# A change to a kernel

A Trainium2 kernel in Tile. Each change is traced through the code before it is run; then its result is given, and at the end why.

## The inputs

From the reference program:

~~~python
D_MODEL = 1024
BATCH = 1
SEQ = 1024
DEPTH = 1
DEC_BATCH = 8
DEC_SEQ = 16
PAST_LEN = 512
CHUNK = 64
N_HEADS = 8
HEAD_DIM = 64
ATTN_WIDTH = N_HEADS * HEAD_DIM
POOL_WINDOWS = (2, 4, 8, 16)
N_POOL_GROUPS = len(POOL_WINDOWS)
POOL_WIDTH = D_MODEL // 2
POOL_GROUP = POOL_WIDTH // N_POOL_GROUPS
POOL_STATE = max(POOL_WINDOWS) - 1
D_FF = 2816
CONV_WIDTH = 3
Q_BLOCK = 128
EPS = 1e-6
IN_WIDTH = 3 * ATTN_WIDTH + POOL_WIDTH + 2 * D_MODEL
kernel_name = "stick_breaking_pool_hybrid_stream_step"
_drawn_inputs = setup_inputs
def setup_inputs(seed: int = 0) -> dict:
    key = jax.random.key(seed)
    ks = jax.random.split(key, 24)
    f32 = jnp.float32
    nrm = lambda k, shape, scale: jax.random.normal(k, shape, f32) * scale
    return {
        "x_prompt": nrm(ks[0], (BATCH, SEQ, D_MODEL), 1.0),
        "x_sample": nrm(ks[1], (DEC_BATCH, DEC_SEQ, D_MODEL), 1.0),
        "cache_k": nrm(ks[2], (DEPTH, DEC_BATCH, PAST_LEN, N_HEADS, HEAD_DIM), 1.0),
        "cache_v": nrm(ks[3], (DEPTH, DEC_BATCH, PAST_LEN, N_HEADS, HEAD_DIM), 1.0),
        "state_pool": nrm(ks[4], (DEPTH, DEC_BATCH, POOL_STATE, POOL_WIDTH), 1.0),
        "state_conv": nrm(ks[5], (DEPTH, DEC_BATCH, CONV_WIDTH - 1, 2 * D_FF), 1.0),
        "norm_mix": 1.0 + nrm(ks[6], (DEPTH, D_MODEL), 0.02),
        "w_in": nrm(ks[7], (DEPTH, D_MODEL, IN_WIDTH), D_MODEL ** -0.5),
        "w_a": nrm(ks[8], (DEPTH, ATTN_WIDTH, D_MODEL), ATTN_WIDTH ** -0.5),
        "w_b": nrm(ks[9], (DEPTH, POOL_WIDTH, D_MODEL), POOL_WIDTH ** -0.5),
        "pool_w": nrm(ks[10], (DEPTH, N_POOL_GROUPS, POOL_GROUP, POOL_GROUP), POOL_GROUP ** -0.5),
        "pool_scale": 1.0 + nrm(ks[11], (DEPTH, POOL_WIDTH), 0.02),
        "w_o": nrm(ks[12], (DEPTH, D_MODEL, D_MODEL), D_MODEL ** -0.5),
        "norm_ffn": 1.0 + nrm(ks[13], (DEPTH, D_MODEL), 0.02),
        "w_up": nrm(ks[14], (DEPTH, D_MODEL, 2 * D_FF), D_MODEL ** -0.5),
        "conv_w": nrm(ks[15], (DEPTH, CONV_WIDTH, 2 * D_FF), CONV_WIDTH ** -0.5),
        "conv_b": nrm(ks[16], (DEPTH, 2 * D_FF), 0.01),
        "w_down": nrm(ks[17], (DEPTH, D_FF, D_MODEL), D_FF ** -0.5),
        "norm_final": 1.0 + nrm(ks[18], (D_MODEL,), 0.02),
    }
def setup_inputs(seed=0):
    import zlib
    import numpy as np
    out = dict(_drawn_inputs(seed))
    spreads = {}
    factors = {'norm_mix': 2.73,
     'pool_scale': 5.954,
     'norm_ffn': 7.404,
     'conv_b': 28.674,
     'norm_final': 24.298,
     'cache_k': 3.725}
    for name, (base, spread) in spreads.items():
        noise = np.random.default_rng([zlib.crc32(name.encode()), seed]).standard_normal(out[name].shape)
        drawn = base * np.exp(spread * noise) if base else spread * noise
        out[name] = __import__('jax').numpy.asarray(drawn.astype(out[name].dtype))
    for name, factor in factors.items():
        out[name] = (out[name] * factor).astype(out[name].dtype)
    return out
~~~

## The kernel

This version passes the check below. Parts that the changes do not touch are left out, as marked.

~~~python
from contextlib import ExitStack
import concourse.bass as bass
import concourse.tile as tile
from concourse import mybir
from concourse.masks import make_identity
from concourse._compat import with_exitstack
F32 = mybir.dt.float32
F32R = mybir.dt.float32r
BF16 = mybir.dt.bfloat16
AF = mybir.ActivationFunctionType
ALU = mybir.AluOpType
PSUM = bass.MemoryType.PSUM
DRAM = bass.MemoryType.DRAM
P = 128
D = 1024
SEQ = 1024
NB = 8
NS = 16
PAST = 512
HD = 64
AW = 512
DFF = 2816
NU = DFF // P
POOLW = (2, 4, 8, 16)
PST = 15
T = P + SEQ
NT = T // P
KD = D // P
CH = 384
NCH = T // CH
EPS = 1e-6
BIG = -(2.0 ** 100)
SCALE = HD ** -0.5
# ... lines 34 to 42 left out
):
# ... lines 44 to 49 left out
    def f32(ap):
        return ap.bitcast(F32)
    def mk_pool(name, side=None, space=None, stack=ctx):
        kw = dict(name=name, bufs=1)
        if space is not None:
            kw["space"] = space
        if side is not None:
            kw["side"] = side
        if space != DRAM:
            kw["reuse_waits"] = "tile"
        return stack.enter_context(tc.tile_pool(**kw))
    dram = mk_pool("dram", space=DRAM)
    cp = mk_pool("consts", "left")
    wp = mk_pool("weights", "left")
    sp_tb = [dram.tile([P, T], F32, name=f"sp_tb{c}") for c in range(KD)]
    sp_ga = [dram.tile([P, T], F32, name=f"sp_ga{c}") for c in range(KD)]
    sp_at = [dram.tile([P, SEQ], F32, name=f"sp_at{c}") for c in range(4)]
    ident = cp.tile([P, P], F32, name="ident")
# ... lines 68 to 97 stand in the diff
    w_in3 = w_in2.rearrange("(k p) c -> p k c", p=P)
    w_a3 = w_a[0].rearrange("(k p) c -> p k c", p=P)
# ... lines 100 to 107 stand in the diff
        pe.matmul(ps, lhsT=ll, rhs=rh, start=False, stop=stop)
    xp2 = x_prompt[0]
    xs3 = x_sample.rearrange("b t d -> t b d")
    def load_rows(dst, t, p2d, s3d):
        sync.dma_start(dst, s3d if t == 0 else p2d[(t - 1) * P:t * P, :])
    def store_rows(src, t, p2d, s3d):
        sync.dma_start(s3d if t == 0 else p2d[(t - 1) * P:t * P, :], src)
    def rms(pp, xt, gb, out, nm):
        ssq = pp.tile([P, 1], F32, tag="ssq", bufs=4, name=f"ssq_{nm}")
        act.activation(out, xt, AF.Square, accum_out=ssq)
        rs = pp.tile([P, 1], F32, tag="rs", bufs=4, name=f"rs_{nm}")
# ... lines 119 to 129 stand in the diff
        for k in range(nk):
            mm3(ps, hi[:, k, col:col + P], lo[:, k, col:col + P], th[:, k, o:o + n], tl[:, k, o:o + n],
                k == 0, k == nk - 1)
    def weave(main, fill):
        tm = sum(c for c, _ in main)
        tf = sum(c for c, _ in fill)
        am = af = 0.0
        i = 0
        for c, fn in main:
            fn()
            am += c
            while i < len(fill) and (af + 0.5 * fill[i][0]) * tm <= am * tf:
                fill[i][1]()
                af += fill[i][0]
# ... lines 144 to 151 stand in the diff
        return psp.tile([P, n], F32, tag="pj", bufs=2, name=nm)
    s_h = ExitStack()
    hp = mk_pool("hT", "right", stack=s_h)
    hTh = hp.tile([P, KD, T], F32R, name="hTh")
    hTl = hp.tile([P, KD, T], F32R, name="hTl")
    SB = PST * NB
    UZ = SB + P
    UP = UZ + PST
    UL = UP + SEQ
    CORD = (1, 2, 0)
    def chunk_parts(ps, c, dst, off_s, off_p):
        if c == 0:
            return [(dst[:, off_s:off_s + P], ps[:, 0:P]), (dst[:, off_p:off_p + CH - P], ps[:, P:CH])]
# ... lines 165 to 176 left out
    def norm_in(t):
# ... lines 178 to 181 left out
        xn = p1.tile([P, D], F32, tag="xn", bufs=3, name=f"xn{t}")
# ... lines 183 to 185 left out
        ps = pj(CH, f"u{g}_{c}")
        proj(ps, wt, 0, hTh, hTl, KD, c * CH)
        for d_, s_ in chunk_parts(ps, c, U[g], SB, UP):
# ... lines 189 to 192 left out
    for g in (3, 2):
        wu[g] = load_col(w_in3, 3 * AW + g * P, f"wu{g}")
# ... lines 195 to 198 left out
    wu[1] = load_col(w_in3, 3 * AW + P, "wu1")
    raw = p1.tile([P, KD, P], F32, name="wu0_r")
    wu[0] = (p1.tile([P, KD, P], F32R, name="wu0_h"), p1.tile([P, KD, P], F32R, name="wu0_l"))
    sync.dma_start(raw, w_in3[:, :, 3 * AW:3 * AW + P])
    act.copy(wu[0][0], raw)
# ... lines 204 to 209 stand in the diff
    for g in (3, 2, 1):
        u_unit(g, 2, wu[g])
    u_unit(0, 1, wu[0])
    u_unit(0, 2, wu[0])
    ps = psp.tile([P, 4], F32, tag="tp", bufs=2, name="tr_psrow")
    pe.transpose(ps, psrow, ident[:4, :4])
    dve.tensor_copy(pscale, ps)
    for g in (3, 2, 1, 0):
        pool.memset(U[g][:, UZ:UP], 0.0)
        ps = psp.tile([P, 120], F32, tag="tp", bufs=2, name=f"tr_sp{g}")
        pe.transpose(ps, spool[:, g * P:(g + 1) * P], ident[:120, :120])
# ... lines 221 to 257 left out
        ps = psp.tile([P, 2, P], F32, tag="av", bufs=1, name=f"tr_u{g}")
# ... lines 259 to 274 left out
        tbs[c8] = p1.tile([P, T], F32, tag="tb", bufs=3, name=f"tb{c8}")
# ... lines 276 to 280 left out
    def branch_b(c8):
        if c8 % 2 == 0:
            wbs[c8 // 2] = load_w(lambda r: [(r, w_b3[:, :, c8 * P:c8 * P + 2 * P])], [4, 2 * P], f"wb{c8}")
        tb = tbs[c8]
        for c in range(NCH):
            ps = psp.tile([P, CH], F32, tag="z", bufs=3, name=f"bb{c8}_{c}")
            proj(ps, wbs[c8 // 2], (c8 % 2) * P, pmh, pml, 4, c * CH)
            cs = slice(c * CH, (c + 1) * CH)
# ... lines 289 to 301 left out
    for c8 in range(KD):
        branch_b(c8)
        if c8 + 3 < KD:
            gate_b(c8 + 3)
    s1.close()
    s_u.close()
    s_samp = ExitStack()
    smp = mk_pool("samp", "left", stack=s_samp)
    qs_h = smp.tile([P, 4, P], F32R, name="qs_h")
    qs_l = smp.tile([P, 4, P], F32R, name="qs_l")
# ... lines 312 to 317 stand in the diff
    vview = (v_prompt[0, 0].rearrange("t h d -> t (h d)"), v_sample[0].rearrange("b t h d -> t b (h d)"))
    state = {}
    def qkv_units(p):
        units = []
# ... lines 322 to 346 stand in the diff
                for half in range(2):
                    ks = slice(half * 4, half * 4 + 4)
# ... lines 349 to 356 stand in the diff
                hi, lo = cell["kv"][k // 4]
# ... lines 358 to 364 stand in the diff
            store_rows(st[:, 0:P], t, kview[0][:, ps_], kview[1][:, :, ps_])
            store_rows(st[:, P:2 * P], t, vview[0][:, ps_], vview[1][:, :, ps_])
            if t == 0:
                pool.tensor_copy(vs[:, ps_], st[:, P:2 * P])
# ... lines 369 to 396 stand in the diff
            proj(ps, wt, 0, hTh, hTl, KD, c * CH)
            act.copy(ga[:, c * CH:(c + 1) * CH], ps)
        return [(3.9, lambda c=c: unit(c)) for c in range(NCH)]
    def gate_a_finish(cs):
        for c8 in cs:
# ... lines 402 to 410 stand in the diff
        act.activation(ev, ev, AF.Exp, scale=-1.0)
        act.activation(ev, ev, AF.Ln, bias=1.0)
        dve.scalar_tensor_tensor(ev, z, 0.0, ev, ALU.max, ALU.add)
        init = 0.0 if prev is None else prev[:, 0:1]
        dve.tensor_tensor_scan(Sv[:, ::-1], ev[:, ::-1], ev[:, ::-1], init, ALU.add, ALU.bypass)
        dve.tensor_tensor(ev, z, Sv, ALU.subtract)
        if outs is None:
            act.activation(ev, ev, AF.Exp)
        else:
            for dst, sl in outs:
                act.activation(ev[:, sl] if dst is None else dst, ev[:, sl], AF.Exp)
# ... lines 422 to 428 stand in the diff
        chunks = []
        def chunk(i, b0, nb, last):
            w = nb * P
            qc = slice(i * P, (i + 1) * P)
            kc = slice(b0 * P, b0 * P + w)
# ... lines 434 to 445 stand in the diff
            n = i + 1
            parts = [(0, n)] if n <= 4 else [(n - n // 2, n // 2), (0, n - n // 2)]
            for k, (b0, nb) in enumerate(parts):
                chunks.append((4 * (nb * P * 0.833 + 100) / 1000,
                               lambda i=i, b0=b0, nb=nb, k=k: chunk(i, b0, nb, k == 0)))
        nk = 2 * sb + 2
        cell = {}
        def tr(kb):
            diag = kb == nk - 2
            tp = psp.tile([P, 512], F32, tag="tp", bufs=2, name=f"tr_a{p}_{hh}_{sb}_{kb}")
# ... lines 456 to 463 left out
            ah = p2.tile([P, 512], F32R, tag="ah", bufs=2, name=f"ah{p}_{hh}_{sb}_{kb}")
            al = p2.tile([P, 512], F32R, tag="al", bufs=2, name=f"al{p}_{hh}_{sb}_{kb}")
            split(ah[:, :n], al[:, :n], tp[:, :n])
            cell[kb] = (ah, al, n, diag)
        def avm(kb):
            if "av" not in cell:
                cell["av"] = psp.tile([P, 2 * P], F32, tag="av", bufs=1, name=f"av{p}_{hh}_{sb}")
            av = cell["av"]
            ah, al, n, diag = cell.pop(kb)
            for j in range(2):
                v2 = vhl[:, kb + j, hh].rearrange("p a b -> p (a b)")
                dst = av[:, P:2 * P] if (diag and j == 1) else av
# ... lines 476 to 478 left out
            if kb == 0:
                if (p, sb) not in ats:
                    ats[p, sb] = p2.tile([P, 2 * P], F32, tag="at", bufs=2, name=f"at{p}_{sb}")
                at = ats[p, sb]
# ... lines 483 to 489 left out
        for k, kb in enumerate(kbs):
# ... lines 491 to 494 left out
            pieces.append((0.6, piece))
        pieces.append((0.4, lambda: avm(kbs[-1])))
        return chunks, pieces
    def zip_lists(a, b):
# ... lines 499 to 501 left out
        for i, x in enumerate(a):
            out.append(x)
            while j < nb_ and (j + 1) * na <= (i + 1) * nb_:
                out.append(b[j])
                j += 1
# ... lines 507 to 530 stand in the diff
    mh12 = m12p.tile([P, KD, C2], F32R, name="mh12")
    ml12 = m12p.tile([P, KD, C2], F32R, name="ml12")
    s_at = ExitStack()
# ... lines 534 to 649 stand in the diff
        if b > 0:
            main.append((1.0, lambda b=b: s_tr(b - 1)))
        if b + 1 < NB:
            for p in range(4):
# ... lines 654 to 671 stand in the diff
    al0 = p4.tile([P, 4, CH], F32R, name="al0")
    for p in range(4):
        atr = p4.tile([P, 2 * P], F32, tag="atr0", bufs=2, name=f"atr0_{p}")
# ... lines 675 to 696 stand in the diff
    sync.dma_start(gffn, norm_ffn[0:1, :].to_broadcast([P, D]))
    def conv_prep():
        vrow = p5.tile([44, 4, P], F32, name="vrow")
        for j in range(3):
            sync.dma_start(vrow[:, j, :], conv_w[0, j].rearrange("(m p) -> m p", p=P))
        sync.dma_start(vrow[:, 3, :], conv_b[0].rearrange("(m p) -> m p", p=P))
        ps = psp.tile([P, 4, 44], F32, tag="tp", bufs=2, name="tr_vrow")
        for j in range(4):
            pe.transpose(ps[:, j, :], vrow[:, j, :], ident[:44, :44])
# ... lines 706 to 745 stand in the diff
    EL = EP + SEQ
    gts = {}
    def up_unit(m):
        cc = []
        for s_ in range(2):
            u = s_ * NU + m
            wt = load_col(w_up3, u * P, f"wup{u}")
            E = p6.tile([P, EL], F32, tag="E", bufs=3, name=f"E{u}")
            C = p6.tile([P, T], F32, tag="C", bufs=3, name=f"C{u}")
            pool.memset(E[:, EZ:EP], 0.0)
# ... lines 756 to 762 stand in the diff
                    proj(ps, wt, 0, mh12, ml12, KD, (c - 1) * CH)
                for d_, s2_ in chunk_parts(ps, c, E, 16, EP):
                    act.copy(d_, s2_)
                act.activation(C[:, cs], ps, AF.Identity, scale=convp[:, 2, u:u + 1], bias=convp[:, 3, u:u + 1])
            for tap, sh in ((1, 1), (0, 2)):
                wv = convp[:, tap, u:u + 1]
                dve.scalar_tensor_tensor(C[:, 0:P], E[:, 16 - 8 * sh:EZ - 8 * sh], wv, C[:, 0:P], ALU.mult, ALU.add)
                dve.scalar_tensor_tensor(C[:, P:T], E[:, EP - sh:EL - sh], wv, C[:, P:T], ALU.mult, ALU.add)
            pool.tensor_copy(convo[:, u, 0:16], E[:, P:EZ])
            pool.tensor_copy(convo[:, u, 16:18], E[:, EL - 2:EL])
            cc.append(C)
        act.activation(cc[0], cc[0], AF.Gelu_apprx_tanh)
        dve.tensor_tensor(cc[0], cc[0], cc[1], ALU.mult)
        gh = p6.tile([P, T], F32R, tag="gh", bufs=3, name=f"gh{m}")
        gl = p6.tile([P, T], F32R, tag="gl", bufs=3, name=f"gl{m}")
        split(gh, gl, cc[0])
        gts[m] = (gh, gl)
    def final_norm(t):
        yo = p6.tile([P, D], F32, tag="C", bufs=3, name=f"yo{t}")
        rms(p6, x1[t], gfin, yo, f"y{t}")
        store_rows(yo, t, y_prompt[0], y_sample.rearrange("b t d -> t b d"))
    def down_group(ms, last=False):
# ... lines 785 to 804 stand in the diff
            act.copy(st[:, :n, :], ps[:, :n, :])
            c0 = (s_ * NU + m0) * P
            sync.dma_start(conv_sample[0, :, :, c0:c0 + n * P].rearrange("b j c -> j b c"), st[0:16, :n, :])
            sync.dma_start(conv_prompt[0, 0, :, c0:c0 + n * P], st[16:18, :n, :])
    for m in range(NU):
        up_unit(m)
        if m >= 2 and m % 2 == 0 and m < NU - 2:
            down_group([m - 2, m - 1])
        if m == NU - 1:
            down_group([NU - 4, NU - 3])
    conv_rows(0)
    conv_rows(1)
    gfin = p6.tile([P, D], F32, tag="E", bufs=3, name="gfin")
    sync.dma_start(gfin, norm_final.rearrange("(o d) -> o d", o=1).to_broadcast([P, D]))
    down_group([NU - 2, NU - 1], last=True)
_INS = ['x_prompt', 'x_sample', 'cache_k', 'cache_v', 'state_pool', 'state_conv',
# ... lines 821 to 827 left out
def kernel(**inputs):
    import numpy as _np
    import concourse.bacc as _bacc
# ... lines 831 to 837 stand in the diff
        arrays[f"in_{name}_dram"] = a
        args.append(nc.dram_tensor(f"in_{name}_dram", a.shape, _mybir.dt.from_np(a.dtype), kind="ExternalInput").ap())
    for i, (shape, dtype) in enumerate(_OUTS):
        dt = _mybir.dt.from_np(_np.dtype(dtype))
        args.append(nc.dram_tensor(f"out_{i}_dram", shape, dt, kind="ExternalOutput").ap())
# ... lines 843 to 846 left out
~~~

## The check

Each version is built for the chip and then run in the instruction-level simulator with its race detector on. The run must end, and the outputs must be finite and agree with the reference within bounds. A version can fail by a data race, a semaphore race, a deadlock, NaN or inf, wrong values, a read of memory that it has not written, or a refusal by the build. The simulator fills memory that was never written with NaN and refuses most reads of bytes that still belong to an earlier tile. Tile gives a tile its slot at its first write; tiles of one tag take their slots in the order in which the code first writes them, while other ready work may be reordered; a deadlock over slots is found when the kernel is built.

## Change 1, to the kernel above

~~~diff
--- before.py
+++ after.py
@@ -68,30 +68,22 @@
     make_identity(nc, ident)
     ident16 = cp.tile([P, P], BF16, name="ident16")
     make_identity(nc, ident16)
-    mask = cp.tile([P, P], BF16, name="mask")
-    pool.memset(mask, 0.0)
-    pool.affine_select(out=mask, in_=mask, pattern=[[-1, P]], compare_op=ALU.is_gt,
-                       fill=BIG, base=0, channel_multiplier=1)
-    rep16 = cp.tile([16, P], BF16, name="rep16")
-    for h in range(8):
-        pool.tensor_copy(rep16[:, h * 16:(h + 1) * 16], ident16[:16, :16])
     neg_half = cp.tile([P, 1], F32, name="neg_half")
     pool.memset(neg_half, -0.5)
-    wcnt = cp.tile([P, 4, 16], F32, name="wcnt")
-    for g, w in enumerate(POOLW):
-        for j in range(w - 1):
-            pool.memset(wcnt[:, g, j:j + 1], 1.0 / (j + 1))
     pscale = cp.tile([P, 4], F32, name="pscale")
     def split(hi, lo, src):
         act.copy(hi, src)
         dve.tensor_tensor(lo, src, f32(hi), ALU.subtract)
-    def load_w(srcs, shape, name):
+    def load_w(srcs, shape, name, on_pool=False):
         raw = wp.tile([P] + shape, F32, tag="raw", bufs=2, name=f"{name}_r")
         hi = wp.tile([P] + shape, F32R, tag="hi", bufs=3, name=f"{name}_h")
         lo = wp.tile([P] + shape, F32R, tag="lo", bufs=3, name=f"{name}_l")
         for dst, src in srcs(raw):
             sync.dma_start(dst, src)
-        act.copy(hi, raw)
+        if on_pool:
+            pool.tensor_scalar(hi, raw, 1.0, None, ALU.mult)
+        else:
+            act.copy(hi, raw)
         pool.tensor_tensor(lo, raw, f32(hi), ALU.subtract)
         return hi, lo
     w_in2 = w_in[0]
@@ -100,8 +92,8 @@
     w_b3 = w_b[0].rearrange("(k p) c -> p k c", p=P)
     w_o3 = w_o[0].rearrange("(k p) c -> p k c", p=P)
     w_up3 = w_up[0].rearrange("(k p) c -> p k c", p=P)
-    def load_col(w3, c0, name):
-        return load_w(lambda r: [(r, w3[:, :, c0:c0 + P])], [KD, P], name)
+    def load_col(w3, c0, name, on_pool=False):
+        return load_w(lambda r: [(r, w3[:, :, c0:c0 + P])], [KD, P], name, on_pool)
     def mm3(ps, lh, ll, rh, rl, start, stop):
         pe.matmul(ps, lhsT=lh, rhs=rh, start=start, stop=False)
         pe.matmul(ps, lhsT=lh, rhs=rl, start=False, stop=False)
@@ -119,11 +111,13 @@
         pool.tensor_scalar(rs, ssq, 1.0 / D, EPS, ALU.mult, ALU.add)
         pool.tensor_tensor(rs, rs, neg_half, ALU.pow)
         dve.scalar_tensor_tensor(out, xt, rs, gb, ALU.mult, ALU.mult)
-    def to_T(tag, xn, th, tl, o, nm):
+    def to_T(tag, xn, th, tl, o, nm, pin=False):
         for j in range(2):
             ps = psp.tile([P, 4, P], F32, tag=tag[0], bufs=tag[1], name=f"tr_{nm}_{j}")
             for k in range(4):
-                pe.transpose(ps[:, k, :], xn[:, (4 * j + k) * P:(4 * j + k + 1) * P], ident)
+                ins = pe.transpose(ps[:, k, :], xn[:, (4 * j + k) * P:(4 * j + k + 1) * P], ident)
+                if pin and j == 0 and k == 0:
+                    tc.keep_in_program_order(ins)
             split(th[:, 4 * j:4 * j + 4, o:o + P], tl[:, 4 * j:4 * j + 4, o:o + P], ps)
     def proj(ps, wt, col, th, tl, nk, o, n=CH):
         hi, lo = wt
@@ -144,8 +138,7 @@
                 i += 1
         for _, fn in fill[i:]:
             fn()
-    s_ps = ExitStack()
-    psp = mk_pool("ps", space=PSUM, stack=s_ps)
+    psp = mk_pool("ps", space=PSUM)
     ZT = ("z", 3)
     TT = ("tp", 2)
     def pj(n, nm):
@@ -204,6 +197,17 @@
     pool.tensor_tensor(wu[0][1], raw, f32(wu[0][0]), ALU.subtract)
     for t in (1, 2, 0):
         norm_in(t)
+    mask = cp.tile([P, P], BF16, name="mask")
+    pool.memset(mask, 0.0)
+    pool.affine_select(out=mask, in_=mask, pattern=[[-1, P]], compare_op=ALU.is_gt,
+                       fill=BIG, base=0, channel_multiplier=1)
+    rep16 = cp.tile([16, P], BF16, name="rep16")
+    for h in range(8):
+        pool.tensor_copy(rep16[:, h * 16:(h + 1) * 16], ident16[:16, :16])
+    wcnt = cp.tile([P, 4, 16], F32, name="wcnt")
+    for g, w in enumerate(POOLW):
+        for j in range(w - 1):
+            pool.memset(wcnt[:, g, j:j + 1], 1.0 / (j + 1))
     sync.dma_start(spool, state_pool[0].rearrange("b j c -> j b c"))
     sync.dma_start(psrow, pool_scale[0].rearrange("(m p) -> m p", p=P))
     u_unit(1, 1, wu[1])
@@ -312,6 +316,7 @@
     ks_h = smp.tile([P, 4, P], F32R, name="ks_h")
     ks_l = smp.tile([P, 4, P], F32R, name="ks_l")
     vs = smp.tile([P, AW], F32, name="vs")
+    asmp = smp.tile([P, 4, P], F32, name="asmp")
     s2 = ExitStack()
     p2 = mk_pool("p2", "left", stack=s2)
     kview = (k_prompt[0, 0].rearrange("t h d -> t (h d)"), k_sample[0].rearrange("b t h d -> t b (h d)"))
@@ -322,25 +327,30 @@
         cell = {}
         def q_unit(c):
             if c == 0:
-                qh = p2.tile([P, SEQ], F32R, tag="qh", bufs=2, name=f"qh{p}")
+                qd = [p2.tile([P, SEQ], F32R, tag=f"qd{i}", bufs=2, name=f"qd{i}_{p}") for i in range(2)]
                 ql = p2.tile([P, SEQ], F32R, tag="ql", bufs=2, name=f"ql{p}")
-                kh = p2.tile([P, SEQ], F32R, tag="kh", bufs=2, name=f"kh{p}")
-                kl = p2.tile([P, SEQ], F32R, tag="kl", bufs=2, name=f"kl{p}")
+                kk = [p2.tile([P, SEQ], F32R, tag=f"kk{i}", bufs=2, name=f"kk{i}_{p}") for i in range(2)]
                 vhl = p2.tile([P, NT - 1, 2, 2, HD], F32R, tag="vhl", bufs=2, name=f"vhl{p}")
-                state[p] = (qh, ql, kh, kl, vhl)
-                cell["q"] = load_col(w_in3, p * P, f"wq{p}")
-            qh, ql = state[p][:2]
+                state[p] = (qd, ql, kk, vhl)
+                cell["q"] = load_col(w_in3, p * P, f"wq{p}", True)
+            qd, ql = state[p][:2]
             ps = pj(CH, f"q{p}_{c}")
             proj(ps, cell["q"], 0, hTh, hTl, KD, c * CH)
+            o0, n, src = 0, CH, ps
             if c == 0:
-                parts = [(ps[:, 0:P], qs_h[:, p, :], qs_l[:, p, :]),
-                         (ps[:, P:CH], qh[:, 0:CH - P], ql[:, 0:CH - P])]
+                act.activation(qs_h[:, p, :], ps[:, 0:P], AF.Copy, scale=SCALE)
+                dve.scalar_tensor_tensor(qs_l[:, p, :], ps[:, 0:P], SCALE, f32(qs_h[:, p, :]),
+                                         ALU.mult, ALU.subtract)
+                n, src = CH - P, ps[:, P:CH]
             else:
-                o = c * CH - P
-                parts = [(ps, qh[:, o:o + CH], ql[:, o:o + CH])]
-            for s_, h_, l_ in parts:
-                act.activation(h_, s_, AF.Copy, scale=SCALE)
-                dve.scalar_tensor_tensor(l_, s_, SCALE, f32(h_), ALU.mult, ALU.subtract)
+                o0 = c * CH - P
+            o = slice(o0, o0 + n)
+            for hh in range(2):
+                own = slice(hh * HD, (hh + 1) * HD)
+                oth = slice((1 - hh) * HD, (2 - hh) * HD)
+                act.activation(qd[hh][own, o], src[own], AF.Copy, scale=SCALE)
+                act.activation(qd[hh][oth, o], src[own], AF.Copy, scale=SCALE)
+                dve.scalar_tensor_tensor(ql[own, o], src[own], SCALE, f32(qd[hh][own, o]), ALU.mult, ALU.subtract)
         def kv_unit(t):
             if t == 0:
                 cell["kv"] = []
@@ -349,8 +359,8 @@
                     cell["kv"].append(load_w(
                         lambda r: [(r[:, :, 0, :], w_in3[:, ks, AW + p * P:AW + p * P + P]),
                                    (r[:, :, 1, :], w_in3[:, ks, 2 * AW + p * P:2 * AW + p * P + P])],
-                        [4, 2, P], f"wkv{p}_{half}"))
-            _, _, kh, kl, vhl = state[p]
+                        [4, 2, P], f"wkv{p}_{half}", True))
+            vhl = state[p][3]
             ps = pj(2 * P, f"kv{p}_{t}")
             tk = slice(t * P, (t + 1) * P)
             for k in range(KD):
@@ -358,7 +368,7 @@
                 mm3(ps, hTh[:, k, tk], hTl[:, k, tk],
                     hi[:, k % 4].rearrange("p a b -> p (a b)"), lo[:, k % 4].rearrange("p a b -> p (a b)"),
                     k == 0, k == KD - 1)
-            st = p2.tile([P, 2 * P], F32, tag="kvst", bufs=2, name=f"kvst{p}_{t}")
+            st = p2.tile([P, 2 * P], F32, tag="kvst", bufs=5, name=f"kvst{p}_{t}")
             act.copy(st, ps)
             cell[t] = st
             ps_ = slice(p * P, (p + 1) * P)
@@ -369,28 +379,34 @@
             else:
                 sv = st[:, P:2 * P].rearrange("p (h d) -> p h d", h=2)
                 split(vhl[:, t - 1, :, 0, :], vhl[:, t - 1, :, 1, :], sv)
-            if t > 0:
-                k_tr(t - 1)
-        def k_tr(t):
-            _, _, kh, kl, _ = state[p]
-            tp = psp.tile([P, P], F32, tag="tp", bufs=2, name=f"tr_k{p}_{t}")
-            pe.transpose(tp, cell.pop(t)[:, 0:P], ident)
-            if t == 0:
+        def k_tr(ts_):
+            kk = state[p][2]
+            n = len(ts_) * P
+            tp = psp.tile([P, n], F32, tag="tp", bufs=2, name=f"tr_k{p}_{ts_[0]}")
+            for i, t in enumerate(ts_):
+                pe.transpose(tp[:, i * P:(i + 1) * P], cell.pop(t)[:, 0:P], ident)
+            if ts_[0] == 0:
                 split(ks_h[:, p, :], ks_l[:, p, :], tp)
-            else:
-                o = slice((t - 1) * P, t * P)
-                split(kh[:, o], kl[:, o], tp)
+                return
+            o = slice((ts_[0] - 1) * P, (ts_[0] - 1) * P + n)
+            for hh in range(2):
+                own = slice(hh * HD, (hh + 1) * HD)
+                oth = slice((1 - hh) * HD, (2 - hh) * HD)
+                act.copy(kk[hh][own, o], tp[own])
+                dve.tensor_tensor(kk[hh][oth, o], tp[own], f32(kk[hh][own, o]), ALU.subtract)
         for c in range(NCH):
             units.append((3.9, lambda c=c: q_unit(c)))
         for t in range(NT):
             units.append((2.7, lambda t=t: kv_unit(t)))
-        units.append((0.3, lambda: k_tr(NT - 1)))
+            for ts_, after in (((0,), 1), ((1, 2, 3, 4), 5), ((5, 6, 7, 8), 8)):
+                if t == after:
+                    units.append((0.4, lambda ts_=ts_: k_tr(ts_)))
         return units
     gas = {}
     def gate_a_units(c8):
         def unit(c):
             if c == 0:
-                gas[c8] = (load_col(w_in3, 4 * AW + c8 * P, f"wga{c8}"),
+                gas[c8] = (load_col(w_in3, 4 * AW + c8 * P, f"wga{c8}", True),
                            p2.tile([P, T], F32, tag="ga", bufs=2, name=f"ga{c8}"))
             wt, ga = gas[c8]
             ps = pj(CH, f"ga{c8}_{c}")
@@ -402,9 +418,9 @@
             ga = gas.pop(c8)[1]
             tc.keep_in_program_order(act.activation(ga, ga, AF.Sigmoid))
             sync.dma_start(sp_ga[c8], ga)
-    def break_chain(pp, z, w, prev, tags, nm, outs=None):
-        e = pp.tile([P, tags[2]], F32, tag=tags[0], bufs=tags[3], name=f"e{nm}")
-        S = pp.tile([P, tags[2]], F32, tag=tags[1], bufs=tags[4], name=f"S{nm}")
+    def break_chain(pp, z, w, prev, nm, outs=None):
+        e = pp.tile([P, 512], F32, tag="e", bufs=7, name=f"e{nm}")
+        S = pp.tile([P, 512], F32, tag="S", bufs=3, name=f"S{nm}")
         ev = e[:, :w]
         Sv = S[:, :w]
         act.activation(ev, z, AF.Abs)
@@ -422,7 +438,7 @@
         return e, S
     ats = {}
     def attn_unit(p, sb, hh):
-        qh, ql, kh, kl, vhl = state[p]
+        qd, ql, kk, vhl = state[p]
         hs = slice(hh * HD, (hh + 1) * HD)
         blocks = {}
         prevS = {}
@@ -434,12 +450,11 @@
             nm = f"{p}_{hh}_{i}_{b0}"
             z = psp.tile([P, 512], F32, tag="z", bufs=3, name=f"z{nm}")
             zv = z[:, :w]
-            pe.matmul(zv, lhsT=qh[hs, qc], rhs=kh[hs, kc], start=True, stop=False)
-            pe.matmul(zv, lhsT=qh[hs, qc], rhs=kl[hs, kc], start=False, stop=False)
-            pe.matmul(zv, lhsT=ql[hs, qc], rhs=kh[hs, kc], start=False, stop=not last)
+            pe.matmul(zv, lhsT=qd[hh][:, qc], rhs=kk[hh][:, kc], start=True, stop=False)
+            pe.matmul(zv, lhsT=ql[hs, qc], rhs=kk[hh][hs, kc], start=False, stop=not last)
             if last:
                 pe.matmul(z[:, w - P:w], lhsT=ident16, rhs=mask, start=False, stop=True)
-            e, prevS[i] = break_chain(p2, zv, w, prevS.get(i), ("e", "S", 512, 7, 3), nm)
+            e, prevS[i] = break_chain(p2, zv, w, prevS.get(i), nm)
             for j in range(nb):
                 blocks[i, b0 + j] = e[:, j * P:(j + 1) * P]
         for i in (2 * sb, 2 * sb + 1):
@@ -507,24 +522,132 @@
         return out + b[j:]
     def exp_set():
         tc.keep_in_program_order(nc.scalar.preload_act_table_set("natural_log_exp_and_others"))
+    KA = PAST + NS
+    KL = PAST // 2
+    KR = KA - KL
+    bst = {}
+    qb = []
+    def s_setup():
+        for i in range(2):
+            q_ = p2.tile([P, 2, AW], F32R, tag="ql", bufs=2, name=f"qb{i}")
+            for j in range(2):
+                pool.memset(f32(q_[:, j, :]), 0.0)
+            qb.append(q_)
+    def s_load(b):
+        kr = p2.tile([P, 4, AW], F32, tag="vhl", bufs=2, name=f"kr{b}")
+        sync.dma_start(kr, cache_k[0, b].rearrange("(n p) h d -> p n (h d)", p=P))
+        vr = []
+        for i in range(2):
+            v_ = p2.tile([P, 2, AW], F32, tag=f"qd{i}", bufs=2, name=f"vr{b}_{i}")
+            sync.dma_start(v_, cache_v[0, b, 2 * i * P:2 * (i + 1) * P].rearrange("(n p) h d -> p n (h d)", p=P))
+            vr.append(v_)
+        bst[b] = dict(kr=kr, vr=vr)
+    def s_kt(b, p):
+        d_ = bst[b]
+        if p == 0:
+            for hl, src in (("h", ks_h), ("l", ks_l)):
+                d_[hl] = [p2.tile([P, 2, KA], F32R, tag=f"kk{i}", bufs=2, name=f"kt{hl}{b}_{i}") for i in range(2)]
+                for i in range(2):
+                    pool.tensor_copy(d_[hl][i][:, :, PAST:KA],
+                                     f32(src[:, 2 * i:2 * i + 2, :].rearrange("p a (t b) -> p a t b", b=NB)[:, :, :, b]))
+            for j, src in enumerate((qs_h, qs_l)):
+                for hh in range(2):
+                    hs = slice(hh * HD, (hh + 1) * HD)
+                    q_ = qb[b % 2]
+                    sv = f32(src[hs].rearrange("p a (t b) -> p a t b", b=NB)[:, :, :, b])
+                    pool.tensor_copy(q_[hs, j, 0:480].rearrange("p (a s) -> p a s", s=160)[:, :, hh * NS:(hh + 1) * NS],
+                                     sv[:, 0:3, :])
+                    pool.tensor_copy(q_[hs, j, 480 + hh * NS:480 + (hh + 1) * NS], sv[:, 3, :])
+        tp = psp.tile([P, PAST], F32, tag="tp", bufs=2, name=f"tr_kc{b}_{p}")
+        for n in range(4):
+            pe.transpose(tp[:, n * P:(n + 1) * P], d_["kr"][:, n, p * P:(p + 1) * P], ident)
+        split(d_["h"][p // 2][:, p % 2, :PAST], d_["l"][p // 2][:, p % 2, :PAST], tp)
+    def s_qk(b):
+        d_ = bst[b]
+        d_["tail"] = p2.tile([P, NS, NB], F32, tag="kvst", bufs=5, name=f"atail{b}")
+        pool.memset(d_["tail"], 0.0)
+        prev = None
+        for n in (1, 0):
+            w = KR if n else KL
+            z = psp.tile([P, KR], F32, tag="z", bufs=3, name=f"zs{b}_{n}")
+            kc = slice(KL, KA) if n else slice(0, KL)
+            for p in range(4):
+                pc = slice(p * P, (p + 1) * P)
+                mm3(z[:, :w], qb[b % 2][:, 0, pc], qb[b % 2][:, 1, pc],
+                    d_["h"][p // 2][:, p % 2, kc], d_["l"][p // 2][:, p % 2, kc], p == 0, n == 0 and p == 3)
+            outs = None
+            if n == 1:
+                pe.matmul(z[:, KL:KR], lhsT=rep16, rhs=mask[:16, :16], start=False, stop=True)
+                outs = [(None, slice(0, KL)), (d_["tail"][:, :, b], slice(KL, KR))]
+            d_[n], prev = break_chain(p2, z[:, :w], w, prev, f"s{b}_{n}", outs)
+    def s_tr(b):
+        d_ = bst[b]
+        a3 = p2.tile([P, 4, P], F32, tag="ah", bufs=2, name=f"a3_{b}")
+        a3t = p2.tile([P, P], F32, tag="kvst", bufs=5, name=f"a3t_{b}")
+        tp = psp.tile([P, 4, P], F32, tag="tp", bufs=2, name=f"tr_as{b}")
+        tq = psp.tile([P, P], F32, tag="tp", bufs=2, name=f"tr_at{b}")
+        for n in range(4):
+            pe.transpose(tp[:, n, :], d_[n // 2][:, (n % 2) * P:(n % 2 + 1) * P], ident)
+        pe.transpose(tq, d_["tail"].rearrange("p a b -> p (a b)"), ident)
+        act.copy(a3, tp)
+        act.copy(a3t, tq)
+        d_["a3"] = (a3, a3t)
+    def s_av(b):
+        d_ = bst.pop(b)
+        a3, a3t = d_["a3"]
+        av = psp.tile([P, 4, 32], F32, tag="av", bufs=1, name=f"avs{b}")
+        for p in range(4):
+            pc, rc = slice(p * P, (p + 1) * P), slice(p * 32, (p + 1) * 32)
+            for n in range(4):
+                pe.matmul(av[:, p, :], lhsT=d_["vr"][n // 2][:, n % 2, pc], rhs=a3[:, n, rc], start=(n == 0), stop=False)
+            pe.matmul(av[:, p, :], lhsT=vs[:, pc], rhs=a3t[:, rc], start=False, stop=True)
+        for hh in range(2):
+            hs = slice(hh * HD, (hh + 1) * HD)
+            dve.tensor_copy(asmp[hs].rearrange("p a (t b) -> p a t b", b=NB)[:, :, :, b],
+                            av[hs, :, hh * NS:(hh + 1) * NS])
+    was = {}
+    def merge_unit(pp, tg, c8, c, th, tl, o, mhc, mlc):
+        key = (c8 // 2, c == 0)
+        if key not in was:
+            q_ = c8 // 2
+            was[key] = load_w(lambda r: [(r, w_a3[:, :, q_ * 2 * P:(q_ + 1) * 2 * P])], [4, 2 * P],
+                              f"wa{q_}_{int(c == 0)}", True)
+        cs = slice(c * CH, (c + 1) * CH)
+        ga = pp.tile([P, CH], F32, tag=tg[0], bufs=2, name=f"gar{c8}_{c}")
+        tb = pp.tile([P, CH], F32, tag=tg[1], bufs=2, name=f"tbr{c8}_{c}")
+        sync.dma_start(ga, sp_ga[c8][:, cs])
+        sync.dma_start(tb, sp_tb[c8][:, cs])
+        ps = pj(CH, f"br_a{c8}_{c}")
+        proj(ps, was[key], (c8 % 2) * P, th, tl, 4, o)
+        dve.tensor_tensor(ga, ps, ga, ALU.mult)
+        pool.tensor_tensor(ga, ga, tb, ALU.add)
+        split(mhc[:, c8, o:o + CH], mlc[:, c8, o:o + CH], ga)
     for _, fn in qkv_units(0):
         fn()
     exp_set()
     late = []
+    GA = ((0,), (1,), (2, 3), (4, 5, 6, 7))
     for p in range(4):
         main = []
+        if p == 3:
+            main.append((0.1, lambda: s_load(0)))
         for sb in (3, 2, 1, 0):
             for hh in range(2):
                 chunks, pieces = attn_unit(p, sb, hh)
                 main += zip_lists(chunks, late)
                 late = pieces
-        fill = (qkv_units(p + 1) if p < 3 else []) + gate_a_units(2 * p) + gate_a_units(2 * p + 1)
+        fill = qkv_units(p + 1) if p < 3 else []
+        for i, c8 in enumerate(GA[p]):
+            fill += gate_a_units(c8)
+            if i == 1 and p == 3:
+                fill.append((0.1, lambda: gate_a_finish((4, 5))))
+                fill.append((0.1, exp_set))
+        if p == 3:
+            s_setup()
         weave(main, fill)
-        gate_a_finish((2 * p, 2 * p + 1))
-        exp_set()
-    for _, fn in late:
-        fn()
-    s2.close()
+        if p > 0:
+            gate_a_finish(((), (0, 1), (2, 3), (6, 7))[p])
+            exp_set()
     s_h.close()
     m12p = mk_pool("m12", "right")
     C2 = T - CH
@@ -534,116 +657,18 @@
     atp = mk_pool("at12", "right", stack=s_at)
     ah12 = atp.tile([P, 4, C2], F32R, name="ah12")
     al12 = atp.tile([P, 4, C2], F32R, name="al12")
-    asmp = smp.tile([P, 4, P], F32, name="asmp")
-    s3 = ExitStack()
-    p3 = mk_pool("p3", "left", stack=s3)
-    QS = 160
-    qb = []
-    for i in range(2):
-        hl = []
-        for nm in ("h", "l"):
-            q_ = p3.tile([P, 4 * QS], F32R, name=f"qb{nm}{i}")
-            zr = p3.tile([P, 4 * QS], F32, tag="zr", bufs=1, name=f"zr{nm}{i}")
-            pool.memset(zr, 0.0)
-            dve.tensor_copy(q_, zr)
-            hl.append(q_)
-        qb.append(hl)
-    atail = p3.tile([P, NB, NS, NB], F32, name="atail")
-    pool.memset(atail, 0.0)
-    for p in range(4):
-        for c in range(2):
-            atr = p3.tile([P, CH], F32, tag="atr", bufs=2, name=f"atr{p}_{c}")
-            o = slice(c * CH, (c + 1) * CH)
-            sync.dma_start(atr, sp_at[p][:, 2 * P + c * CH:2 * P + (c + 1) * CH])
+    def at_load(p):
+        for c in range(3):
+            atr = p2.tile([P, 2 * P], F32, tag="at", bufs=2, name=f"atr{p}_{c}")
+            o = slice(c * 2 * P, (c + 1) * 2 * P)
+            sync.dma_start(atr, sp_at[p][:, (c + 1) * 2 * P:(c + 2) * 2 * P])
             act.copy(ah12[:, p, o], atr)
             pool.tensor_tensor(al12[:, p, o], atr, f32(ah12[:, p, o]), ALU.subtract)
-    KA = PAST + NS
-    KL = PAST // 2
-    KR = KA - KL
-    bst = {}
-    def s_load(b):
-        kr = p3.tile([P, 4, AW], F32, tag="kr", bufs=2, name=f"kr{b}")
-        vr = p3.tile([P, 4, AW], F32, tag="vr", bufs=2, name=f"vr{b}")
-        sync.dma_start(kr, cache_k[0, b].rearrange("(n p) h d -> p n (h d)", p=P))
-        sync.dma_start(vr, cache_v[0, b].rearrange("(n p) h d -> p n (h d)", p=P))
-        bst[b] = dict(kr=kr, vr=vr)
-    def s_kt(b, p):
-        if p == 0:
-            s_load(b)
-        d_ = bst[b]
-        if p == 0:
-            d_["kth"] = p3.tile([P, 4, KA], F32R, tag="kth", bufs=1, name=f"kth{b}")
-            d_["ktl"] = p3.tile([P, 4, KA], F32R, tag="ktl", bufs=1, name=f"ktl{b}")
-            for dst, src in ((d_["kth"], ks_h), (d_["ktl"], ks_l)):
-                pool.tensor_copy(dst[:, :, PAST:KA], f32(src.rearrange("p a (t b) -> p a t b", b=NB)[:, :, :, b]))
-            for q_, src in zip(qb[b % 2], (qs_h, qs_l)):
-                for hh in range(2):
-                    hs = slice(hh * HD, (hh + 1) * HD)
-                    pool.tensor_copy(q_[hs].rearrange("p (a s) -> p a s", s=QS)[:, :, hh * NS:(hh + 1) * NS],
-                                     f32(src[hs].rearrange("p a (t b) -> p a t b", b=NB)[:, :, :, b]))
-        tp = psp.tile([P, PAST], F32, tag="tp", bufs=2, name=f"tr_kc{b}_{p}")
-        for n in range(4):
-            pe.transpose(tp[:, n * P:(n + 1) * P], d_["kr"][:, n, p * P:(p + 1) * P], ident)
-        split(d_["kth"][:, p, :PAST], d_["ktl"][:, p, :PAST], tp)
-    def s_qk(b):
-        d_ = bst[b]
-        prev = None
-        for n in (1, 0):
-            w = KR if n else KL
-            z = psp.tile([P, KR], F32, tag="z", bufs=3, name=f"zs{b}_{n}")
-            kc = slice(KL, KA) if n else slice(0, KL)
-            for p in range(4):
-                pc = slice(p * P, (p + 1) * P)
-                mm3(z[:, :w], qb[b % 2][0][:, pc], qb[b % 2][1][:, pc], d_["kth"][:, p, kc], d_["ktl"][:, p, kc],
-                    p == 0, n == 0 and p == 3)
-            outs = None
-            if n == 1:
-                pe.matmul(z[:, KL:KR], lhsT=rep16, rhs=mask[:16, :16], start=False, stop=True)
-                outs = [(None, slice(0, KL)), (atail[:, b, :, b], slice(KL, KR))]
-            d_[n], prev = break_chain(p3, z[:, :w], w, prev, ("e3", "S3", KR, 4, 2), f"s{b}_{n}", outs)
-    def s_tr(b):
-        d_ = bst[b]
-        a3 = p3.tile([P, 5, P], F32, tag="a3", bufs=2, name=f"a3_{b}")
-        tp = psp.tile([P, 4, P], F32, tag="tp", bufs=2, name=f"tr_as{b}")
-        tq = psp.tile([P, P], F32, tag="tp", bufs=2, name=f"tr_at{b}")
-        for n in range(4):
-            pe.transpose(tp[:, n, :], d_[n // 2][:, (n % 2) * P:(n % 2 + 1) * P], ident)
-        pe.transpose(tq, atail[:, b].rearrange("p a b -> p (a b)"), ident)
-        act.copy(a3[:, 0:4, :], tp)
-        act.copy(a3[:, 4, :], tq)
-        d_["a3"] = a3
-    def s_av(b):
-        d_ = bst.pop(b)
-        a3 = d_["a3"]
-        av = psp.tile([P, 4, 32], F32, tag="av", bufs=1, name=f"avs{b}")
-        for p in range(4):
-            for n in range(5):
-                lv = d_["vr"][:, n, p * P:(p + 1) * P] if n < 4 else vs[:, p * P:(p + 1) * P]
-                pe.matmul(av[:, p, :], lhsT=lv, rhs=a3[:, n, p * 32:(p + 1) * 32], start=(n == 0), stop=(n == 4))
-        for hh in range(2):
-            hs = slice(hh * HD, (hh + 1) * HD)
-            dve.tensor_copy(asmp[hs].rearrange("p a (t b) -> p a t b", b=NB)[:, :, :, b],
-                            av[hs, :, hh * NS:(hh + 1) * NS])
-    was = {}
-    def merge_unit(pp, c8, c, th, tl, o, mhc, mlc):
-        key = (c8 // 2, c == 0)
-        if key not in was:
-            q_ = c8 // 2
-            was[key] = load_w(lambda r: [(r, w_a3[:, :, q_ * 2 * P:(q_ + 1) * 2 * P])], [4, 2 * P],
-                              f"wa{q_}_{int(c == 0)}")
-        cs = slice(c * CH, (c + 1) * CH)
-        ga = pp.tile([P, CH], F32, tag="gar", bufs=2, name=f"gar{c8}_{c}")
-        tb = pp.tile([P, CH], F32, tag="tbr", bufs=2, name=f"tbr{c8}_{c}")
-        sync.dma_start(ga, sp_ga[c8][:, cs])
-        sync.dma_start(tb, sp_tb[c8][:, cs])
-        ps = pj(CH, f"br_a{c8}_{c}")
-        proj(ps, was[key], (c8 % 2) * P, th, tl, 4, o)
-        dve.tensor_tensor(ga, ps, ga, ALU.mult)
-        pool.tensor_tensor(ga, ga, tb, ALU.add)
-        split(mhc[:, c8, o:o + CH], mlc[:, c8, o:o + CH], ga)
+    main = []
     for p in range(4):
-        s_kt(0, p)
-    main = []
+        main.append((0.5, lambda p=p: s_kt(0, p)))
+    main += late
+    main.append((0.1, lambda: s_load(1)))
     for b in range(NB + 1):
         if b < NB:
             main.append((2.7, lambda b=b: s_qk(b)))
@@ -654,18 +679,52 @@
                 main.append((0.5, lambda b=b, p=p: s_kt(b + 1, p)))
         if b > 0:
             main.append((4.3, lambda b=b: s_av(b - 1)))
+        if b + 2 < NB:
+            main.append((0.1, lambda b=b: s_load(b + 2)))
     fill = []
+    for p in range(4):
+        fill.append((1.5, lambda p=p: at_load(p)))
     for c8 in range(KD):
         for c in (1, 2):
-            fill.append((1.9, lambda c8=c8, c=c: merge_unit(p3, c8, c, ah12, al12, (c - 1) * CH, mh12, ml12)))
+            fill.append((1.9, lambda c8=c8, c=c: merge_unit(p2, ("al", "ga"), c8, c, ah12, al12, (c - 1) * CH,
+                                                            mh12, ml12)))
     weave(main, fill)
-    s3.close()
+    s2.close()
     s_at.close()
     m0p = mk_pool("m0", "right")
     mh0 = m0p.tile([P, KD, CH], F32R, name="mh0")
     ml0 = m0p.tile([P, KD, CH], F32R, name="ml0")
     xpool = mk_pool("x1", "right")
     x1 = [xpool.tile([P, D], F32, name=f"x1_{t}") for t in range(NT)]
+    s_wo = ExitStack()
+    wop = mk_pool("wo", "right", stack=s_wo)
+    TORD = (3, 4, 5, 6, 7, 8, 0, 1, 2)
+    def load_wo(hf):
+        wo = []
+        for i in range(4):
+            raw = wp.tile([P, 2, 512], F32, tag="raw", bufs=2, name=f"wo{hf}_{i}_r")
+            hi = wop.tile([P, 2, 512], F32R, tag="woh", bufs=5, name=f"wo{hf}_{i}_h")
+            lo = wop.tile([P, 2, 512], F32R, tag="wol", bufs=5, name=f"wo{hf}_{i}_l")
+            sync.dma_start(raw, w_o3[:, 2 * i:2 * i + 2, hf * 512:(hf + 1) * 512])
+            act.copy(hi, raw)
+            pool.tensor_tensor(lo, raw, f32(hi), ALU.subtract)
+            wo.append((hi, lo))
+        return wo
+    def mcol(t):
+        if t < 3:
+            return mh0, ml0, t * P
+        return mh12, ml12, (t - 3) * P
+    def out_mm(wo, hf, t):
+        th, tl, o = mcol(t)
+        ps = psp.tile([P, 512], F32, tag="z", bufs=3, name=f"o{hf}_{t}")
+        for k in range(KD):
+            hi, lo = wo[k // 2]
+            mm3(ps, th[:, k, o:o + P], tl[:, k, o:o + P], hi[:, k % 2, :], lo[:, k % 2, :], k == 0, k == KD - 1)
+        xs = x1[t][:, hf * 512:(hf + 1) * 512]
+        dve.tensor_tensor(xs, ps, xs, ALU.add)
+    wo = load_wo(0)
+    for t in TORD:
+        load_rows(x1[t], t, xp2, xs3)
     s4 = ExitStack()
     p4 = mk_pool("p4", "left", stack=s4)
     ah0 = p4.tile([P, 4, CH], F32R, name="ah0")
@@ -675,22 +734,17 @@
         sync.dma_start(atr, sp_at[p][:, 0:2 * P])
         act.copy(ah0[:, p, P:CH], atr)
         pool.tensor_tensor(al0[:, p, P:CH], atr, f32(ah0[:, p, P:CH]), ALU.subtract)
+    out_mm(wo, 0, 3)
+    out_mm(wo, 0, 4)
     split(ah0[:, :, 0:P], al0[:, :, 0:P], asmp)
-    for c8 in range(KD):
-        merge_unit(p4, c8, 0, ah0, al0, 0, mh0, ml0)
+    main = [(1.9, lambda c8=c8: merge_unit(p4, ("gar", "tbr"), c8, 0, ah0, al0, 0, mh0, ml0)) for c8 in range(KD)]
+    weave(main, [(5.1, lambda t=t: out_mm(wo, 0, t)) for t in (5, 6, 7, 8)])
     s4.close()
     s_samp.close()
     fcp = mk_pool("fconst", "left")
     sconvT = fcp.tile([P, 2 * NU, 16], F32, name="sconvT")
     convp = fcp.tile([P, 4, 2 * NU], F32, name="convp")
     convo = fcp.tile([P, 2 * NU, 18], F32, name="convo")
-    def mcol(t):
-        if t < 3:
-            return mh0, ml0, t * P
-        return mh12, ml12, (t - 3) * P
-    TORD = (3, 4, 5, 6, 7, 8, 0, 1, 2)
-    for t in TORD:
-        load_rows(x1[t], t, xp2, xs3)
     s5 = ExitStack()
     p5 = mk_pool("p5", "left", stack=s5)
     gffn = p5.tile([P, D], F32, name="gffn")
@@ -706,40 +760,33 @@
         act.copy(convp, ps)
         for i in range(6):
             n0, n1 = i * 8, min(i * 8 + 8, 2 * NU)
-            sr = p5.tile([16, 8, P], F32, tag="scr", bufs=1, name=f"scr{i}")
+            sr = p5.tile([16, 8, P], F32, tag="scr", bufs=2, name=f"scr{i}")
             sync.dma_start(sr[:, :n1 - n0, :], state_conv[0, :, :, n0 * P:n1 * P].rearrange("b j c -> j b c"))
             ps = psp.tile([P, 8, 16], F32, tag="tp", bufs=2, name=f"tr_sc{i}")
             for m in range(n0, n1):
                 pe.transpose(ps[:, m - n0, :], sr[:, m - n0, :], ident[:16, :16])
             act.copy(sconvT[:, n0:n1, :], ps[:, :n1 - n0, :])
-    for hf in range(2):
-        wo = []
-        for i in range(4):
-            raw = wp.tile([P, 2, 512], F32, tag="raw", bufs=2, name=f"wo{hf}_{i}_r")
-            hi = p5.tile([P, 2, 512], F32R, tag="woh", bufs=5, name=f"wo{hf}_{i}_h")
-            lo = p5.tile([P, 2, 512], F32R, tag="wol", bufs=5, name=f"wo{hf}_{i}_l")
-            sync.dma_start(raw, w_o3[:, 2 * i:2 * i + 2, hf * 512:(hf + 1) * 512])
-            act.copy(hi, raw)
-            pool.tensor_tensor(lo, raw, f32(hi), ALU.subtract)
-            wo.append((hi, lo))
-        for t in TORD:
-            th, tl, o = mcol(t)
-            ps = pj(512, f"o{hf}_{t}")
-            for k in range(KD):
-                hi, lo = wo[k // 2]
-                mm3(ps, th[:, k, o:o + P], tl[:, k, o:o + P], hi[:, k % 2, :], lo[:, k % 2, :],
-                    k == 0, k == KD - 1)
-            xs = x1[t][:, hf * 512:(hf + 1) * 512]
-            dve.tensor_tensor(xs, ps, xs, ALU.add)
-            if hf == 1:
-                xn = p5.tile([P, D], F32, tag="xn5", bufs=2, name=f"xnf{t}")
-                rms(p5, x1[t], gffn, xn, f"f{t}")
-                to_T(ZT, xn, th, tl, o, f"f{t}")
-        if hf == 0:
-            conv_prep()
+    xns = {}
+    def norm2(t):
+        xn = p5.tile([P, D], F32, tag="xn5", bufs=3, name=f"xnf{t}")
+        rms(p5, x1[t], gffn, xn, f"f{t}")
+        xns[t] = xn
+    def norm2_T(t, pin=True):
+        th, tl, o = mcol(t)
+        to_T(("pj", 2), xns.pop(t), th, tl, o, f"f{t}", pin)
+    for t in (0, 1, 2):
+        out_mm(wo, 0, t)
+    wo = load_wo(1)
+    conv_prep()
+    for i, t in enumerate(TORD):
+        out_mm(wo, 1, t)
+        norm2(t)
+        if i >= 2:
+            norm2_T(TORD[i - 2])
+    for t in TORD[-2:]:
+        norm2_T(t, False)
     s5.close()
-    s_ps.close()
-    psf = mk_pool("psf", space=PSUM)
+    s_wo.close()
     p6 = mk_pool("p6", "left")
     EZ = 16 + P
     EP = EZ + 2
@@ -756,7 +803,7 @@
             pool.tensor_copy(E[:, 0:16], sconvT[:, u, :])
             for c in CORD:
                 cs = slice(c * CH, (c + 1) * CH)
-                ps = psf.tile([P, CH], F32, tag="up", bufs=4, name=f"up{u}_{c}")
+                ps = psp.tile([P, CH], F32, tag="z", bufs=3, name=f"up{u}_{c}")
                 if c == 0:
                     proj(ps, wt, 0, mh0, ml0, KD, 0)
                 else:
@@ -785,20 +832,20 @@
         ws = [load_w(lambda r: [(r, w_down[0, m * P:(m + 1) * P, :])], [D], f"wd{m}") for m in ms]
         for t in range(NT):
             tk = slice(t * P, (t + 1) * P)
-            ps = psf.tile([P, D], F32, tag="dn", bufs=2, name=f"dn{ms[0]}_{t}")
             for hf in range(2):
+                ps = psp.tile([P, 512], F32, tag="tp" if hf else "pj", bufs=2, name=f"dn{ms[0]}_{t}_{hf}")
                 hs = slice(hf * 512, (hf + 1) * 512)
                 for i, m in enumerate(ms):
                     gh, gl = gts[m]
                     wh, wl = ws[i]
-                    mm3(ps[:, hs], gh[:, tk], gl[:, tk], wh[:, hs], wl[:, hs], i == 0, i == len(ms) - 1)
-            dve.tensor_tensor(x1[t], ps, x1[t], ALU.add)
+                    mm3(ps, gh[:, tk], gl[:, tk], wh[:, hs], wl[:, hs], i == 0, i == len(ms) - 1)
+                dve.tensor_tensor(x1[t][:, hs], ps, x1[t][:, hs], ALU.add)
             if last:
                 final_norm(t)
     def conv_rows(s_):
         for m0 in range(0, NU, 4):
             n = min(4, NU - m0)
-            ps = psf.tile([18, 4, P], F32, tag="up", bufs=4, name=f"tr_co{s_}_{m0}")
+            ps = psp.tile([18, 4, P], F32, tag="av", bufs=1, name=f"tr_co{s_}_{m0}")
             for j in range(n):
                 pe.transpose(ps[:, j, :], convo[:, s_ * NU + m0 + j, :], ident)
             st = p6.tile([18, 4, P], F32, tag="cst", bufs=2, name=f"cst{s_}_{m0}")
@@ -831,7 +878,7 @@
     import concourse.tile as _tile
     from concourse import mybir as _mybir
     from concourse.bass_utils import run_bass_kernel_spmd as _run
-    nc = _bacc.Bacc("TRN2", target_bir_lowering=False, num_devices=1)
+    nc = _bacc.Bacc("TRN2", target_bir_lowering=False, num_devices=1, dynamic_dma_scratch_size=1024)
     arrays, args = {}, []
     for name in _INS:
         a = _np.ascontiguousarray(inputs[name])
~~~

### Trace

1. The hunks in order.
 - Constants: `mask`, `rep16` and `wcnt` move below `norm_in`.
 - `load_w` and `load_col` gain `on_pool`, a Pool rounding copy.
 - `to_T` gains `pin`. `psp` lives to the end.
 - `asmp` moves ahead of `p2`.
 - q/k: `qd0`, `qd1`, `kk0`, `kk1` replace `qh`, `kh`, `kl`. `kvst` goes to 5 slots and `k_tr` is batched.
 - `break_chain` has fixed tags. z takes two matmuls instead of three.
 - The sample phase moves into `p2` tags `ql`, `vhl`, `qd*`, `kk*`, `kvst`, `ah`, `e`, `S`. Gates are regrouped by `GA`.
 - `at_load` uses tag `at`; merges use `al` and `ga`.
 - `wo` becomes a right pool, hf=0 overlaps the merges, and `norm2_T` lags by two.
 - Up/down use `z`, `pj`, `tp`; conv rows use `av`. DMA scratch is 1024.

2. Constants. `wcnt`, `mask` and `rep16` are still written before the first printed readers: `mask` in `chunk`, `rep16` in `s_qk`. The pooling lines, which would read `wcnt`, are left out but follow `u_unit`. Closed.

3. q/k algebra. For hh=0, `qd[0]` holds q_hi of head 0 in rows 0-63 and the same values again in 64-127. `kk[0]` holds k_hi in 0-63 and `tp[own] - k_hi` in 64-127. The 128-row product is q_hi·k_hi + q_hi·k_lo. The second matmul adds q_lo·k_hi over `hs`, which is the old three terms. For hh=1 the halves swap. The copies shift partitions by 64, between quadrant starts 0 and 64. Does the DVE subtract have two SBUF inputs in different quadrants, the case for which the Trainium skill (VectorE) gives a hang rule? No: `tp` is in PSUM, and `f32(kk[hh][own, o])` is the only SBUF input.

4. `k_tr` and `kvst`. Units run t=0, t=1, k_tr(0), 2, 3, 4, 5, k_tr(1..4), 6, 7, 8, k_tr(5..8). At t=5 tiles 1-5 are live, five slots exactly, tile 0 having been transposed. At t=8 tiles 5-8 are live. For (5,6,7,8) the offset is 4·128=512 and n=512, ending at 1024. The PSUM tile is 2 KiB, one bank. Closed.

5. Gates. p=0 makes ga0, p=1 makes ga1, then finish (0,1). p=2: (2,3). p=3: 4, 5, finish, then 6, 7, finish. At most two `ga` tiles live, matching `bufs=2`; every c8 is finished once before `merge_unit` reads `sp_ga`.

6. Slots borrowed at p=3. `s_setup` traces memsets of `qb0` and `qb1` in tag `ql`. `qb0` follows `ql2`, whose chunks all precede. `qb1` follows `ql3`, read by chunks traced later. Is there a cycle? Those chunks need `qd`, `kk`, `mask`, `z`, `e`, `S`, none waiting on `qb1`; other ready Pool work may pass the memset. `kr0` in `vhl` follows `vhl2`, read by the late pieces of p=2; those do not need `kr0`. `vr0_i` follows `qd{i}_2`, already traced. Closed, given that ready work is reordered.

7. Sample loop. In `s_kt(b,0)` each of `kk0` and `kk1` gets an h tile and an l tile, filling both slots. `s_kt(b+1)` is traced after `s_qk(b)`, the last reader of set b. `s_load(b+2)` at trip b wants `vr(b)`'s slot, read by `s_av(b)` at trip b+1. `s_av(b)` needs only `vr(b)`, `a3`, `a3t` and `vs`, so no cycle. `s_load(1)` follows the late pieces that free `vhl3`. At b=5, `s_load(7)` is the last; b=8 runs only `s_tr(7)` and `s_av(7)`.

8. `qb` indices. Block p spans columns p·128 to p·128+128, and head hh of pair p belongs at p·32+hh·16 inside it, hence p·160+hh·16. The view 0:480 with s=160 gives p=0, 1, 2. The extra copy at 480+hh·16 gives p=3, ending at 512. The rest is memset over both j. Every byte the matmul reads has a writer.

9. That memset writes through `f32(q_[:, j, :])`, where the old code rounded a zero tile with `tensor_copy` into F32R. Does the build accept an F32R matmul operand partly written as F32? Zero is unchanged by rounding, so values hold. The Trainium skill does not say whether a builder check looks at the writer's dtype. This stays open as a refusal risk.

10. Tail. `d_["tail"]` [P,16,8] is zeroed per b and column b is written by the Exp. Transposed, its rows are (t b), matching `vs` rows. `a3` has four blocks: n//2=0 reads `d_[0]` columns 0-255, n//2=1 reads `d_[1]` columns 0-255. `av` groups open and close one at a time in one bank. Closed.

11. `at_load` columns are 256-511, 512-767, 768-1023, destinations 0-767; right. Could late pieces and the fill hold each other's slots in `at` and `al`? Main starts with 2.0 of `s_kt` and roughly 1.0 of late work, against totals near 82 and 36. Only `at_load(0)` is traced before late ends, and no `al` merge tile. Late work does not read `ah12`. No cycle.

12. Space in the sample phase, bytes per partition.
 - `p2`: qd 16384, ql 8192, kk 16896 (tile 2·528·4=4224), vhl 16384, kvst 5120, ga 9216, e 14336, S 6144, ah 4096, al 4096, at 2048, avt 1024: 103936.
 - samp 12288, weights 32768, constants about 1600, m12 plus at12 73728 (equal to hT).
 - Total 224320. The Trainium skill (SBUF) gives 224 KiB = 229376; less 1024 leaves 228352. It fits by about 4 KB.
 - Later: right 151552 with `wo`; left with `p4` about 67100, with `p5` about 68000. Both fit.

13. PSUM. `pj` 2, `tp` 2, `z` 3, `av` 1 make 8 banks. `dn` is now [P,512], one bank; the conv tile is 2 KiB.

14. End. `out_mm` hf=0 covers 3-8 with `p4` and 0-2 after it. `norm2_T(TORD[i-2])` rewrites columns whose hf=1 reader was traced two trips earlier. `xn5` has 3 slots: `norm2(i)` needs tile i-3, freed by `norm2_T` at trip i-1. The pinned PE transpose waits only on earlier traced work. `woh` has 5 slots; the second load follows all hf=0 readers. Pools `s5`, then `s_wo`, close in stack order on each side. `final_norm(t)` follows both halves.

15. Pool rounding: `pool.tensor_scalar(hi, raw, 1.0, None, ALU.mult)` works SBUF to SBUF, legal for Pool; `lo` then takes the remainder of the same `hi`.

16. Forecast: no certain fault appears. The riskiest new access is the `vr`/`kr`/`qb` reuse of attention slots, closed by the absence of any dependence from the old readers onto the new tiles. The remaining doubts are the F32 memset into an F32R operand and slot order at build. A pass is the likelier result.

Verdict before the run: it passes the check (chance of passing: 75 in 100).

### Result

The version passed the check.

## Why change 1 passed

A near version was refused by the build:

~~~text
AssertionError: memset: ap has dtype dt.float32r, which MEMSET cannot write (the compiler back end fails NEFF generation with NCC_IXCG864, an ISA check); memset a float32 bitcast of the access pattern instead, ap.bitcast(dt.float32), which fills it with the constant's float32 bits (a float32r matmul truncates the low 12 mantissa bits of whatever the tile holds)
  line 892, in kernel: trunk_kernel(tc, *args)
  line 647, in trunk_kernel: s_setup()
  line 535, in s_setup: pool.memset(q_[:, j, :], 0.0)
~~~

From that version to this one:

~~~diff
--- before.py
+++ after.py
@@ -139,6 +139,5 @@
         for _, fn in fill[i:]:
             fn()
-    s_ps = ExitStack()
-    psp = mk_pool("ps", space=PSUM, stack=s_ps)
+    psp = mk_pool("ps", space=PSUM)
     ZT = ("z", 3)
     TT = ("tp", 2)
@@ -533,5 +532,5 @@
             q_ = p2.tile([P, 2, AW], F32R, tag="ql", bufs=2, name=f"qb{i}")
             for j in range(2):
-                pool.memset(q_[:, j, :], 0.0)
+                pool.memset(f32(q_[:, j, :]), 0.0)
             qb.append(q_)
     def s_load(b):
@@ -773,7 +772,7 @@
         rms(p5, x1[t], gffn, xn, f"f{t}")
         xns[t] = xn
-    def norm2_T(t):
+    def norm2_T(t, pin=True):
         th, tl, o = mcol(t)
-        to_T(("pj", 2), xns.pop(t), th, tl, o, f"f{t}", True)
+        to_T(("pj", 2), xns.pop(t), th, tl, o, f"f{t}", pin)
     for t in (0, 1, 2):
         out_mm(wo, 0, t)
@@ -785,4 +784,7 @@
         if i >= 2:
             norm2_T(TORD[i - 2])
+    for t in TORD[-2:]:
+        norm2_T(t, False)
+    s5.close()
     s_wo.close()
     p6 = mk_pool("p6", "left")
@@ -854,7 +856,4 @@
     for m in range(NU):
         up_unit(m)
-        if m == 0:
-            for t in TORD[-2:]:
-                norm2_T(t)
         if m >= 2 and m % 2 == 0 and m < NU - 2:
             down_group([m - 2, m - 1])
~~~

The place that could most easily have broken is the zero fill of the reused query tiles, allocated F32R under tag `ql`. This version has `pool.memset(f32(q_[:, j, :]), 0.0)`. The near version had `pool.memset(q_[:, j, :], 0.0)`, and the build stopped in `s_setup` on that line because MEMSET cannot write `dt.float32r`. The rule comes from the message, not from a skill page. `f32` is `ap.bitcast(F32)`, so the same bytes are filled through a float32 view. Truncating the low 12 mantissa bits, which the message ascribes to a float32r matmul, leaves zero unchanged.

In the kernel before the change the question did not arise: `pool.memset(zr, 0.0)` filled an F32 tile and `dve.tensor_copy(q_, zr)` wrote the F32R one. The change removed both.

The near version never got past that line, so its message says nothing about the other edits between the two versions. The slot reuse at `p == 3` holds because the old readers of `ql3` and `vhl2` need nothing from `qb1` or `kr0`. The pass agrees with this, and no run isolates it.

On a chip. No chip run of this version is shown, and a pass in the simulator leaves that open.

The trace in hindsight. Step 9 stopped at the deciding line but asked whether a matmul may read F32R bytes written as F32. The build's rule concerned the dtype of the memset's own operand, which the `f32` view meets. Its doubt is settled: this build accepts the operand. Step 16's doubt about slot order is settled for the build and simulator. Recounted: 103936 for `p2`, 224320 in all with constants near 1600, about 4 KB spare; eight PSUM banks; totals 81.7 and 36.4 in step 11. Step 2 rested on left-out lines for the reader of `wcnt`.

To carry over. When a tile allocated float32r is to be zeroed directly by memset instead of copied from an F32 tile, check that the memset's access pattern is the float32 bitcast, because the build refuses a float32r one.
